# A change to a kernel

A Trainium2 kernel in raw Bass. Each change is traced through the code before it is run; then its result is given, and at the end why.

## The inputs

From the reference program:

~~~python
D_MODEL = 1024
BATCH = 1
SEQ = 256
DEPTH = 2
N_MIXERS = 4
N_MEM = 256
EPS = 1e-6
NEG = -1e30
D_FF = ((8 * D_MODEL // 3 + 255) // 256) * 256
POOL_WINDOWS = (2, 4, 8, 16)
POOL_GROUP = D_MODEL // len(POOL_WINDOWS)
NSA_HEADS = 16
NSA_KV_HEADS = 4
NSA_HEAD_DIM = D_MODEL // NSA_HEADS
NSA_CMP_BLOCK = 32
NSA_CMP_STRIDE = 16
NSA_SEL_BLOCK = 64
NSA_N_SELECT = 16
NSA_WINDOW = 512
NSA_CMP_HIDDEN = 4 * NSA_HEAD_DIM
NSA_Q_BLOCK = 64
NSA_KV_WIDTH = NSA_KV_HEADS * NSA_HEAD_DIM
NSA_FORCE = 1e4
NSA_IN_WIDTH = D_MODEL + 6 * NSA_KV_WIDTH + 3 * NSA_HEADS
GLA_HEADS = 4
GLA_DK = D_MODEL // 2 // GLA_HEADS
GLA_DV = D_MODEL // GLA_HEADS
GLA_GATE_RANK = 16
GLA_TAU = 16.0
GLA_CHUNK = 64
GLA_IN_WIDTH = 2 * GLA_HEADS * GLA_DK + 2 * GLA_HEADS * GLA_DV + GLA_GATE_RANK
CONV_WIDTH = 31
XATTN_HEADS = 4
XATTN_HEAD_DIM = D_MODEL // XATTN_HEADS
F32 = jnp.float32
DEPTH_2 = 1
HEAD_DIM = 64
DIFF_HEADS = 4
DIFF_V_DIM = 2 * HEAD_DIM
DSA_HEADS = 4
DSA_LATENT = 128
def setup_inputs(seed=0):
    out = dict(first_inputs(seed))
    for name, value in second_inputs(seed + 1).items():
        if name != "x":
            out[name + "_2"] = value
    return out
def setup_inputs(seed=0):
    import zlib
    import numpy as np
    out = dict(_drawn_inputs(seed))
    spreads = {}
    factors = {'ffn1_norm': 3.989,
     'mix_norm': 3.039,
     'xattn_norm': 8.0,
     'mem_norm': 8.0,
     'ffn2_norm': 5.268,
     'pool_b': 2.711,
     'norm_mix_2': 4.531,
     'gate_b_2': 8.0,
     'diff_lambda_2': 6.101,
     'diff_subln_2': 8.0,
     'dsa_kv_norm_2': 8.0,
     'norm_mlp_2': 3.582}
    for name, (base, spread) in spreads.items():
        noise = np.random.default_rng([zlib.crc32(name.encode()), seed]).standard_normal(out[name].shape)
        drawn = base * np.exp(spread * noise) if base else spread * noise
        out[name] = __import__('jax').numpy.asarray(drawn.astype(out[name].dtype))
    for name, factor in factors.items():
        out[name] = (out[name] * factor).astype(out[name].dtype)
    return out
~~~

## The kernel

This version passes the check below. Parts that the changes do not touch are left out, as marked.

~~~python
import math
from contextlib import ExitStack
import numpy as np
import concourse.bass as bass
from concourse import mybir
F32 = mybir.dt.float32
F32R = mybir.dt.float32r
ALU = mybir.AluOpType
ACT = mybir.ActivationFunctionType
AX = mybir.AxisListType.X
P = 128
D = 1024
S = 256
T = S // P
KD = D // P
# ... lines 16 to 19 left out
BIG = 3.0e38
# ... lines 21 to 23 left out
N_CMP, CMP_BLOCK, CMP_STRIDE, CMP_HID = 15, 32, 16, 256
COLS = dict(aq=0, ak=512, av=1024, bq=1536, bkv=2048, biq=2176, bik=2432, biw=2464,
            cq=2472, ck=2728, cv=2984, g=3240)
N_BUCKETS, MAX_DISTANCE = 32, 128
# ... lines 28 to 30 left out
C_IDENT, C_FLIP, C_CAUSAL, C_CMP, C_VIS = 0, 128, 256, 512, 544
C_HOT, C_BAND, C_END = 546, 930, 930 + 4 * 384
def constant_table():
# ... lines 34 to 45 left out
    half = N_BUCKETS // 2
    nf = np.maximum(dist, 1).astype(np.float32)
    large = half + (np.log(nf / np.float32(half)) / np.float32(math.log(MAX_DISTANCE / half))
                    * np.float32(N_BUCKETS - half)).astype(np.int32)
    bucket = np.where(dist < half, dist, np.minimum(large, N_BUCKETS - 1))
    bucket = np.where(dist < 0, N_BUCKETS, bucket)
    c[bucket, C_HOT + np.arange(384)] = 1.0
    for w, win in enumerate(POOL_WINDOWS):
        for tile, to in ((0, np.arange(S)), (1, np.arange(P, S))):
# ... lines 55 to 73 left out
def build(nc, A, out):
    ds = bass.ds
    with ExitStack() as ctx:
# ... lines 77 to 85 left out
        aT_hi = sb("aT_hi", [P, KD, S], F32R)
        aT_lo = sb("aT_lo", [P, KD, S], F32R)
        hs = sb("hs", [P, T, 512])
        hT_hi = sb("hT_hi", [P, 4, S], F32R)
        hT_lo = sb("hT_lo", [P, 4, S], F32R)
        gain = sb("gain", [P, 2, D])
        cst = sb("cst", [P, C_HOT])
        area = sb("area", [P, 14000])
        zero = sb("zero", [P, 512], F32R)
        small = sb("small", [P, 68])
        ps = ctx.enter_context(nc.psum_tensor("ps", [P, 8, 512], F32))
        ident = cst[:, C_IDENT:C_IDENT + 128]
        ssq, rstd = small[:, 0:2], small[:, 4:6]
        minus_half = small[:, 6:8]
        col_ss, col_var = small[:, 64:66], small[:, 66:68]
        nmx, den, rec = small[:, 8:14], small[:, 14:20], small[:, 20:26]
# ... lines 102 to 122 left out
        scored, maxed, exped, weighed = sem("scored"), sem("maxed"), sem("exped"), sem("weighed")
        probs_turned, probs_kept, pv_done = sem("probs_turned"), sem("probs_kept"), sem("pv_done")
        o_hi, o_kept = sem("o_hi"), sem("o_kept")
        cmp_scored, cmp_centred, cmp_exped, cmp_weighed = (sem(f"cmp_{n}") for n in ("scored", "centred", "exped", "weighed"))
        cmp_turned, cmp_kept = sem("cmp_turned"), sem("cmp_kept")
        cmp_hid_turned, cmp_hid_kept = sem("cmp_hid_turned"), sem("cmp_hid_kept")
        pos_in, w2_in, gelu_made, cmp_made = (sem(n) for n in ("pos_in", "w2_in", "gelu_made", "cmp_made"))
# ... lines 130 to 142 left out
        qT = area[:, 4096:6144].rearrange("p (k s) -> p k s", k=KD)
# ... lines 144 to 147 left out
        xnf = xn[:, :, :].rearrange("p t n -> p (t n)")
        hsf = hs[:, :, :].rearrange("p t n -> p (t n)")
        Pb = [xnf[:, 512 * b:512 * b + 512] for b in range(4)]
        nmx4, den4, rec4 = small[:, 26:34], small[:, 34:42], small[:, 42:50]
        cross_P = [xnf[:, 256 * b:256 * b + 256] for b in range(4)]
        cross_bank = (2, 3, 6, 7)
        spare = gain[:, 1, :]
        ksT = area[:, 6144:7168].rearrange("p (g s) -> p g s", g=4)
        kwT = area[:, 7168:8192].rearrange("p (g s) -> p g s", g=4)
# ... lines 157 to 160 left out
        nsaP = [area[:, 9344 + 2048 * b:11392 + 2048 * b].rearrange("p (r n) -> p r n", r=4) for b in range(2)]
        nsaPc = [a.rearrange("p (r n) -> p r n", r=4) for a in (area[:, 13440:13952], hsf[:, 512:1024])]
        cmpP = hsf[:, 0:512].rearrange("p (t h n) -> p t h n", t=T, h=NSA_H)[:, :, :, 0:N_CMP]
        cmp_max, cmp_rec = (spare[:, c:c + 32].rearrange("p (t h) -> p t h", t=T) for c in (320, 352))
# ... lines 165 to 171 stand in the diff
        vcmp = spare[0:15, 64:320]
        aTf_hi = aT_hi[:, :, :].rearrange("p k s -> p (k s)")
        aTf_lo = aT_lo[:, :, :].rearrange("p k s -> p (k s)")
        yT = area[:, 0:2048].rearrange("p (k s) -> p k s", k=KD)
# ... lines 176 to 193 left out
        oA = hsf.rearrange("p (t h e) -> p t h e", t=T, h=4)
        PTd = hsf.rearrange("p (h m q) -> p h m q", h=4, m=2)
# ... lines 196 to 198 left out
        Ps = [xnf[:, 256 * b:256 * b + 256] for b in range(4)]
        moba_bias = gain[:, 0, :].rearrange("p (h k) -> p h k", h=4)
        dsa_bias = (xnf[:, 1056:1568].rearrange("p (h k) -> p h k", h=4), bias)
# ... lines 202 to 204 left out
        lat_ss, lat_rstd = small[:, 8:10], small[:, 10:12]
# ... lines 206 to 211 left out
        o_lat, score_part = xnf[:, 1056:1568], xnf[:, 1568:1824]
# ... lines 213 to 218 left out
        work = [xnf[:, 1056:1184], xnf[:, 1184:1440]]
        top8 = [xnf[:, 1824:1832], xnf[:, 1960:1968]]
        subln, kv_gain = xnf[:, 1568:1696], xnf[:, 1832:1960]
# ... lines 222 to 226 left out
        ada_bias = (area[:, 8192:9216], hsf)
        ones = area[:, 13872:14000]
        ssw, root_in, root_out = small[:, 2:4], small[:, 8:12], small[:, 12:16]
# ... lines 230 to 232 left out
        neg_lam, lam2 = small[:, 60:61], small[:, 58:60]
        ss8, var8, rstd8, minus_half8 = (small[:, c:c + 8] for c in (26, 34, 42, 50))
# ... lines 235 to 279 left out
        def _(sp):
# ... lines 281 to 444 left out
            sp.dma_start(cst[:, :], A["constants"][:, 0:C_HOT]).then_inc(const_in, 16)
# ... lines 446 to 453 left out
        def _(pool):
# ... lines 455 to 469 left out
            def load_skew(b):
                pool.dma_start(skew, bass.AP(dist_dram.tensor, 4 * 384 * b, [[1, P], [384, 4], [1, S]])).then_inc(skew_in, 16)
# ... lines 472 to 484 left out
            class Pool:
# ... lines 486 to 591 left out
                def sparse_inputs(self):
# ... lines 593 to 603 left out
                    pool.tensor_tensor(dsa_bias[0], bias[:, :, P:S], sel[0].to_broadcast([P, 4, P]), ALU.add).then_inc(masked, 1)
# ... lines 605 to 618 left out
            pool.memset(minus_half, -0.5).then_inc(pool_step, 1)
# ... lines 620 to 623 left out
        def _(act):
# ... lines 625 to 686 left out
            class Act:
# ... lines 688 to 749 left out
                def ffn(self, w_in, w_out, mem=False, last=False):
# ... lines 751 to 796 left out
                    act.activation(hT_hi[:, 2:4, P:S], hid[:, 1], ACT.Copy).then_inc(hT_hi_made, 1)
# ... lines 798 to 813 left out
                def head(self):
                    stages.next()
                    fresh[0] = False
                    for t in range(T):
                        if t == 0:
                            act.wait_ge(x_half, 2 * x_updates.n - 1)
                            act.activation(hsf, x[:, t, :], ACT.Square, accum_out=ssq[:, t:t + 1]).then_inc(squared, 1)
                        act.wait_ge(squared, c_sq.next())
                        if t:
                            act.wait_ge(x_half, 2 * x_updates.n)
                            act.activation(hsf, x[:, t, :], ACT.Square, accum_out=ssq[:, t:t + 1]).then_inc(squared, 1)
                            act.wait_ge(squared, c_sq.next())
                        act.wait_ge(x_weighed, t + 1)
                        act.activation(hsf, xn[:, t, :], ACT.Square, accum_out=ssw[:, t:t + 1], scale=1.0 / 32).then_inc(squared, 1)
# ... lines 828 to 835 left out
                def query(self, l):
                    enter()
                    def evac(c, b):
                        if c == 0:
                            return act.activation(hs[:, 0, :], ps[:, b, :], ACT.Copy)
                        return act.activation(qT[:, 4:6, :], ps[:, b, :], ACT.Copy, scale=1.0 / 16)
                    def keep_q(c):
                        if c == 0:
                            act.wait_ge(q_turned, l + 1)
                            act.activation(qT[:, 0:2, :], ps[:, half_of_banks(chunk_no.n - 1), :], ACT.Copy, scale=1.0 / 16)\
# ... lines 846 to 848 left out
                def cross_exps(self, u):
                    b = 2 * (u % 4)
                    act.wait_ge(maxed, units.n + u + 1)
                    if u >= 4:
                        act.wait_ge(probs_turned, units.n + u - 3)
                    act.activation(cross_P[u % 4], ps[:, cross_bank[u % 4], 0:S], ACT.Exp, bias=nmx4[:, b:b + 1],
                                   accum_out=den4[:, b:b + 1]).then_inc(exped, 1)
                def cross(self, l):
                    enter()
                    of_values = half_of_banks(chunk_no.n - 1)
                    def keep(u):
                        h, t = u // 2, u % 2
                        act.wait_ge(probs_turned, units.n + u + 1)
                        if h >= 2:
                            act.wait_ge(pv_done, groups.n + h - 1)
                        act.activation(PTc(h)[:, :, t * P:(t + 1) * P],
                                       ps[:, 4 - of_values + u % 2, 0:S].rearrange("p (m q) -> p m q", m=2),
# ... lines 866 to 904 left out
                def nsa_inputs(self):
                    enter()
                    def evac(c, b):
                        if c in (1, 2):
                            return act.activation(qT[:, 4 * c - 4:4 * c - 2, :], ps[:, b, :], ACT.Copy, scale=0.125)
                        if c in (3, 4):
                            return act.drain()
                        if c in (5, 6):
                            return act.activation((ksT, kwT)[c - 5][:, 0:2, :], ps[:, b, :], ACT.Copy)
# ... lines 914 to 924 left out
                def nsa_compress(self):
# ... lines 926 to 929 left out
                    for v in range(2):
                        if v == 0:
                            split(0)
                        done.next(2 * v)
                        act.wait_ge(consumed[2 * v + 1], done.next(2 * v + 1))
                        act.activation(hid_rows[v], ps[0:4 * N_CMP, 4 + v, 0:CMP_HID],
# ... lines 936 to 945 stand in the diff
                    def exps(u):
                        U, t, b = units.n + u, u // 4 % 2, 2 * (u % 4)
                        w = P * (t + 1)
                        act.wait_ge(maxed, U + 1)
                        for j, (c, n) in enumerate(((0, w), (w, w))):
                            last = act.activation(Pb[u % 4][:, c:c + n], Pb[u % 4][:, c:c + n], ACT.Exp, scale=-1.0,
                                                  bias=nmx4[:, b + j:b + j + 1], accum_out=den4[:, b + j:b + j + 1])
                        last.then_inc(exped, 1)
                    def keep(u):
                        gi, t, r = u // 4, u // 4 % 2, u % 4
                        act.wait_ge(probs_turned, units.n + u + 1)
# ... lines 957 to 965 left out
                    def keep_cmp(gi):
                        act.wait_ge(cmp_turned, gi + 1)
                        if gi >= 2:
# ... lines 969 to 980 stand in the diff
                            exps(u + 3)
                        if u % 4 == 2:
                            keep_cmp(u // 4)
# ... lines 984 to 989 left out
                def wide_inputs(self):
                    enter()
                    def evac(c, b):
# ... lines 993 to 1001 left out
                        at = slice(512 * max(c - 1, 0), 512 * max(c - 1, 0) + 512)
                        act.wait_ge(dve_evac, chunk_no.n + 1)
                        return act.activation(bgate[:, :, at], bgate[:, :, at], ACT.Sigmoid)
                    def rectify(c):
                        if c == 7:
                            act.wait_ge(lam_summed, 2)
                            act.activation(lam2, lam2, ACT.Exp).then_inc(lam_made, 1)
# ... lines 1009 to 1022 left out
                def exps(self, u, segs, U, depth=2):
                    b = 2 * (u % depth)
                    act.wait_ge(maxed, U + 1)
                    for j, (c, n) in enumerate(segs):
                        last = act.activation(Pb[u % depth][:, c:c + n], Pb[u % depth][:, c:c + n], ACT.Exp, scale=-1.0,
                                              bias=nmx[:, b + j:b + j + 1], accum_out=den[:, b + j:b + j + 1])
                    last.then_inc(exped, 1)
                def diff(self):
                    enter()
                    def exps(u):
                        w = P * (u % 2 + 1)
                        self.exps(u, ((0, w), (w, w)), units.n + u, depth=3)
                    def keep(u):
                        w = P * (u % 2 + 1)
                        act.wait_ge(probs_turned, units.n + u + 1)
# ... lines 1038 to 1043 left out
                    act.activation(small[:, 62:63], minus_half[:, 0:1], ACT.Exp)
                    exps(0)
                    exps(1)
                    for u in range(8):
                        keep(u)
                        if u + 2 < 8:
                            exps(u + 2)
# ... lines 1051 to 1077 left out
                def sparse_exps(self, u):
                    w = sparse_unit(u)[3]
                    act.wait_ge(maxed, units.n + u + 1)
                    act.activation(Ps[u % 4][:, 0:w], Ps[u % 4][:, 0:w], ACT.Exp, scale=-1.0, bias=nmx[:, u % 4:u % 4 + 1],
                                   accum_out=den[:, u % 4:u % 4 + 1]).then_inc(exped, 1)
                def sparse(self):
# ... lines 1084 to 1086 left out
                    def keep(u):
                        kind, h, t, w = sparse_unit(u)
                        act.wait_ge(probs_turned, units.n + u + 1)
# ... lines 1090 to 1132 left out
                def mlp(self):
# ... lines 1134 to 1164 left out
                    act.activation(hT_hi[:, :, P:S], hid[:, 1], ACT.Copy).then_inc(hT_hi_made, 1)
# ... lines 1166 to 1178 left out
        def _(dve):
# ... lines 1180 to 1199 left out
            def split_half(slot, part):
                if part == 0:
                    dve.wait_ge(hi_ready[slot], uses.next(slot))
                half = slice(1024 * part, 1024 * part + 1024)
# ... lines 1204 to 1261 left out
            class Dve:
# ... lines 1263 to 1313 left out
                def weigh_tile(self, m, t, src, to, modulate=False):
                    dve.wait_ge(rstd_made, 2 * m + t + 1)
                    for c, done_with in enumerate((cols_normed, rows_normed)):
                        half = slice(512 * c, 512 * c + 512)
# ... lines 1318 to 1344 left out
                def ffn(self, w_in, w_out, mem=False, last=False):
# ... lines 1346 to 1408 left out
                    dve.tensor_tensor(hT_lo[:, 2:4, P:S], hid[:, 1], hT_hi[:, 2:4, P:S], ALU.subtract).then_inc(hT_made, 1)
# ... lines 1410 to 1440 left out
                def head(self):
                    stages.next()
                    dve.wait_ge(mod_kept, 4)
                    for t in range(T):
                        dve.wait_ge(rstd_made, 20 + 2 * (t + 1))
                        for c, done_with in enumerate((cols_normed, rows_normed)):
                            half = slice(512 * c, 512 * c + 512)
                            step(dve.scalar_tensor_tensor(out=xn[:, t, half], in0=x[:, t, half], scalar=root_out[:, 2 * t + 1:2 * t + 2],
                                                          in1=gain[:, 1, half], op0=ALU.mult, op1=ALU.mult))
                            dve.tensor_tensor(xn[:, t, half], xn[:, t, half], mod[:, half], ALU.add).then_inc(done_with, 1)
# ... lines 1451 to 1459 left out
                def pool(self):
                    stages.next()
                    def add(t):
                        y = hsf.rearrange("p (c n) -> p c n", c=2)
                        step(dve.tensor_tensor(y, ps[:, 4 + 2 * t:6 + 2 * t, :], pool_s.rearrange("p (c n) -> p c n", c=2), ALU.mult))
                        dve.tensor_tensor(x[:, t, :], x[:, t, :], hsf, ALU.add).then_inc(x_half, 1)
# ... lines 1466 to 1473 left out
                def query(self, l):
                    enter()
                    def evac(c, b):
                        if c == 0:
                            return dve.tensor_copy(hs[:, 1, :], ps[:, b + 1, :])
                        return dve.tensor_scalar(qT[:, 6:8, :], ps[:, b + 1, :].rearrange("p (k n) -> p k n", k=2),
                                                 1.0 / 16, None, ALU.mult)
                    def keep_q(c):
                        if c == 0:
                            dve.wait_ge(q_turned, l + 1)
                            dve.tensor_scalar(qT[:, 2:4, :], ps[:, half_of_banks(chunk_no.n - 1) + 1, :].rearrange("p (k n) -> p k n", k=2),
# ... lines 1485 to 1488 left out
                def cross_top(self, u):
                    dve.wait_ge(scored, units.n + u + 1)
                    dve.tensor_reduce(nmx4[:, 2 * (u % 4):2 * (u % 4) + 1], ps[:, cross_bank[u % 4], 0:S], AX.X, ALU.max, negate=True)                       .then_inc(maxed, 1)
# ... lines 1492 to 1550 left out
                def nsa_inputs(self):
                    enter()
                    def evac(c, b):
                        if c in (1, 2):
                            return dve.tensor_scalar(qT[:, 4 * c - 2:4 * c, :],
                                                     ps[:, b + 1, :].rearrange("p (k n) -> p k n", k=2), 0.125, None, ALU.mult)
                        if c in (3, 4):
# ... lines 1558 to 1560 left out
                            for g in range(4):
                                for a in range(2):
                                    half = slice(64 * a, 64 * a + 64)
                                    src = ps[half, b + g // 2, 256 * (g % 2) + a:256 * (g % 2) + a + 255]
                                    win = bass.AP(src.tensor, src.offset, [list(src.ap[0]), [2, 16], [16, N_CMP]])
                                    last = dve.tensor_tensor(blk[half, v, :, g, :], win,
                                                             posT[half, 16 * v:16 * v + 16].unsqueeze(2)
                                                             .to_broadcast([64, 16, N_CMP]), ALU.add)
                            return last
                        if c in (5, 6):
                            return dve.tensor_copy((ksT, kwT)[c - 5][:, 2:4, :], ps[:, b + 1, :])
# ... lines 1572 to 1575 left out
                    def split_first(c):
                        if c == 5:
                            dve.wait_ge(blk_hi, 1)
                            dve.tensor_tensor(first_lo[:, 0:960], area[:, 9344:10304], first_hi[:, 0:960], ALU.subtract)\
# ... lines 1580 to 1585 stand in the diff
                    dve.wait_ge(aT_hi_made, c_turned.next())
                    dve.tensor_tensor(aTf_lo[:, 960:1920], area[:, 10304:11264], aTf_hi[:, 960:1920], ALU.subtract).then_inc(aT_made, 1)
                    for s in (2, 3, 0, 1):
                        split(s)
                    for v in range(2):
                        done.next(2 * v)
# ... lines 1592 to 1613 stand in the diff
                        dve.wait_ge(exped, units.n + u + 1)
                        step(dve.reciprocal(rec4[:, b:b + 2], den4[:, b:b + 2]))
                        for j in range(2):
                            p = Pb[u % 4][:, w * j:w * j + w]
# ... lines 1618 to 1620 left out
                    def out_lo(gi):
                        g, t = gi // 2, gi % 2
                        dve.wait_ge(o_hi, groups.n + gi + 1)
                        at = (slice(None), slice(2 * g, 2 * g + 2), slice(t * P, (t + 1) * P))
                        dve.tensor_tensor(aT_lo[at], ps[:, 7, 0:256].rearrange("p (j q) -> p j q", j=2),
                                          aT_hi[at], ALU.subtract).then_inc(o_kept, 1)
                    def centre_cmp():
                        mask = cst[:, C_CMP:C_CMP + 32].rearrange("p (t n) -> p t n", t=T)[:, :, 0:N_CMP]
                        dve.wait_ge(cmp_scored, 2)
                        for par in range(2):
                            scores = ps[:, 6 + par, 0:256].rearrange("p (t h n) -> p t h n", t=T, h=NSA_H // 2)[:, :, :, 0:N_CMP]
                            step(dve.tensor_tensor(cmpP[:, :, par::2, :], scores,
                                                   mask.unsqueeze(2).to_broadcast([P, T, NSA_H // 2, N_CMP]), ALU.add))
                        step(dve.tensor_reduce(cmp_max, cmpP, AX.X, ALU.max))
                        dve.tensor_tensor(cmpP, cmpP, cmp_max.unsqueeze(3).to_broadcast(every), ALU.subtract)\
                            .then_inc(cmp_centred, 1)
                    def weigh_cmp():
                        dve.wait_ge(cmp_exped, 1)
                        step(dve.tensor_reduce(cmp_rec, cmpP, AX.X, ALU.add))
                        step(dve.reciprocal(cmp_rec, cmp_rec))
# ... lines 1641 to 1654 stand in the diff
                            out_lo(u // 4 - 1)
                    out_lo(7)
                    units.next(32)
                    groups.next(8)
                    leave()
                def wide_inputs(self):
                    enter()
                    def evac(c, b):
                        if c == 1:
                            dve.tensor_copy(ikT, ps[:, b + 1, 0:S])
# ... lines 1665 to 1702 left out
                def index_sums(self, t):
# ... lines 1704 to 1718 left out
                    step(dve.tensor_tensor(wk, wk, cst[:, C_CAUSAL + S - w:C_CAUSAL + S], ALU.add))
                def index_top(self, t, rounds):
                    for _ in range(rounds):
                        step(dve.max(top8[t], work[t]))
                        step(dve.match_replace(work[t], top8[t], work[t], -BIG))
# ... lines 1724 to 1727 left out
                def diff(self):
                    enter()
                    def top(u):
                        U, h, t, b = units.n + u, u // 2, u % 2, 2 * (u % 3)
                        w = P * (t + 1)
                        dve.wait_ge(scored, U + 1)
                        if u >= 3:
                            dve.wait_ge(probs_turned, U - 2)
                        for j in range(2):
                            last = dve.tensor_tensor_reduce(Pb[u % 3][:, w * j:w * j + w], ps[:, 2 * (u % 3) + j, 0:w],
                                                            bias[:, h, S - w:S], -1.0, BIG, ALU.add, ALU.min,
                                                            nmx[:, b + j:b + j + 1])
                        last.then_inc(maxed, 1)
                    def weigh(u):
                        b, w = 2 * (u % 3), P * (u % 2 + 1)
                        p0, p1 = Pb[u % 3][:, 0:w], Pb[u % 3][:, w:2 * w]
# ... lines 1744 to 1749 left out
                    top(0)
                    top(1)
                    for u in range(8):
                        weigh(u)
                        if u + 2 < 8:
                            top(u + 2)
# ... lines 1756 to 1758 left out
                def sparse_inputs(self):
                    enter()
                    sq = xnf[:, 0:1024]
                    step(dve.tensor_tensor(sq, hsf, hsf, ALU.mult))
# ... lines 1763 to 1771 left out
                    def norm_results(c):
                        if c == 0:
                            dve.wait_ge(powered, 1)
                            o8 = hsf.rearrange("p (u e) -> p u e", u=8)
# ... lines 1776 to 1788 left out
                    def keep_keys(c):
                        if c == 1:
                            dve.wait_ge(branch_kept, 3)
                            dve.tensor_copy(kvT, ps[:, half_of_banks(chunk_no.n + 1), 0:S]).then_inc(kvT_made, 1)
# ... lines 1793 to 1796 left out
                def sparse_top(self, u):
                    kind, h, t, w = sparse_unit(u)
                    dve.wait_ge(scored, units.n + u + 1)
                    if u >= 4:
                        dve.wait_ge(probs_turned, units.n + u - 3)
# ... lines 1802 to 1806 left out
                    dve.tensor_tensor_reduce(Ps[u % 4][:, 0:w], ps[:, sparse_bank[u % 4], 0:w], b, -1.0, BIG, ALU.add, ALU.min,
                                             nmx[:, u % 4:u % 4 + 1]).then_inc(maxed, 1)
# ... lines 1809 to 1865 left out
                def mlp(self):
# ... lines 1867 to 1892 left out
                    dve.tensor_tensor(hT_lo[:, :, P:S], hid[:, 1], hT_hi[:, :, P:S], ALU.subtract).then_inc(hT_made, 1)
                    for s in range(4):
                        done.n[s] += (rounds + 1, rounds + 1, rounds - 1, rounds - 1)[s]
                    def add(t, c):
                        half = slice(512 * c, 512 * c + 512)
# ... lines 1898 to 1923 left out
        def _(pe):
# ... lines 1925 to 1936 left out
            def chunk(pair, n, outs, ready=None, between=None, rows_from=None, half=None):
# ... lines 1938 to 1942 left out
                for j, (kind, *a, o) in enumerate(outs):
                    for k in range(KD):
# ... lines 1945 to 1965 left out
                        if half and j == 0 and k == KD - 1:
                            last.then_inc(half, 1)
# ... lines 1968 to 2001 left out
            class Pe:
# ... lines 2003 to 2064 left out
                def ffn(self, w_in, w_out, mem=False, last=False):
# ... lines 2066 to 2102 left out
                    def turn(i):
                        turn_tile(i, 0, 6, S)
                        turn_tile(i, 1, 6, S).then_inc(hid_turned, 1)
# ... lines 2106 to 2166 left out
                def pool(self):
# ... lines 2168 to 2171 left out
                    for t in range(T):
                        tok = slice(t * P, (t + 1) * P)
# ... lines 2174 to 2181 left out
                def query(self, l):
# ... lines 2183 to 2185 left out
                    def turn_queries():
                        pe.wait_ge(act_evac, chunk_no.n - 1)
                        pe.wait_ge(dve_evac, chunk_no.n - 1)
                        for k in range(4):
                            for t in range(T):
                                c = S * (k % 2) + P * t
# ... lines 2192 to 2198 left out
                def cross_score(self, u):
# ... lines 2200 to 2202 left out
                    for j in range(2):
                        last = pe.matmul(ps[:, cross_bank[u % 4], 0:S], qT[:, 2 * h + j, t * P:(t + 1) * P], kT[:, 2 * h + j, :],
                                         start=j == 0, stop=j == 1)
                    last.then_inc(scored, 1)
                def cross(self, l):
                    stages.next()
                    of_values = half_of_banks(chunk_no.n - 1)
                    def turn(u):
                        U = units.n + u
                        pe.wait_ge(weighed, U + 1)
                        if u >= 2:
                            pe.wait_ge(probs_kept, U - 1)
                        for m in range(2):
                            last = pe.transpose(ps[:, 4 - of_values + u % 2, P * m:P * m + P], cross_P[u % 4][:, P * m:P * m + P], ident)
                        last.then_inc(probs_turned, 1)
                    def values(h):
# ... lines 2219 to 2221 left out
                        for j in range(2):
                            for m in range(2):
                                last = pe.matmul(ps[:, of_values + h % 2, S * j:S * j + S],
# ... lines 2225 to 2242 left out
                def project(self, w, gated=False, part=None):
# ... lines 2244 to 2266 left out
                    chunk(2, 512, rows(bank()), between={(1, 1): sums} if part == 0 else None, half=half_done)
                def nsa_inputs(self):
                    stages.next()
                    chunk(0, 512, rows(bank()), between={(0, 6): self.turn_later}, rows_from=c_turned.n - 4)
                    for c in range(6):
                        b = bank()
                        if c == 2:
                            pe.wait_ge(pos_in, 16)
                            pe.wait_ge(dve_evac, chunk_no.n - 1)
                            pe.transpose(ps[:, b + 2, 0:32], pos_rows, ident[0:32, 0:32])
# ... lines 2277 to 2282 stand in the diff
                    pe.wait_ge(act_evac, chunk_no.n - 1)
                    pe.wait_ge(dve_evac, chunk_no.n - 1)
                    for v in range(2):
                        if v:
                            pe.wait_ge(aT_made, c_turned.next())
                        hi, lo = ((first_hi, first_lo), (aTf_hi, aTf_lo))[v]
                        for j in range(16):
# ... lines 2290 to 2293 left out
                            r = slice(960 * v + 60 * j, 960 * v + 60 * j + n)
                            last = parts(ps[0:n, 4 + v, 0:CMP_HID], hi[:, r], lo[:, r], whi[:, s, c:c + CMP_HID],
                                         wlo[:, s, c:c + CMP_HID], j == 0, j == 15)
                            if j % 8 == 7:
                                last.then_inc(consumed[s], 1)
                    pe.wait_ge(act_evac, chunk_no.n)
                    pe.wait_ge(dve_evac, chunk_no.n)
# ... lines 2301 to 2334 stand in the diff
                        if u >= 2:
                            pe.wait_ge(probs_kept, U - 1)
                        for m in range(2 * (t + 1)):
                            last = pe.transpose(ps[:, 4 + u % 2, P * m:P * m + P], Pb[u % 4][:, P * m:P * m + P], ident)
                        last.then_inc(probs_turned, 1)
                    def values(gi):
# ... lines 2341 to 2345 left out
                        terms = [(vcmp[:, 64 * g:64 * g + 64], nsaPc[gi % 2][0:N_CMP])]
# ... lines 2347 to 2350 left out
                        for n, (v, probs) in enumerate(terms):
                            for half in range(2):
                                last = pe.matmul(ps[64 * half:64 * half + 64, 7, 0:256], v, probs[:, half::2, :],
                                                 start=n == 0, stop=n == len(terms) - 1, skip_group_check=True)
                        last.then_inc(pv_done, 1)
                    def turn_cmp(gi):
                        g, t = gi // 2, gi % 2
                        pe.wait_ge(cmp_weighed, 1)
                        if gi:
                            pe.wait_ge(cmp_kept, gi)
# ... lines 2361 to 2367 stand in the diff
                            last = pe.matmul(ps[:, 6 + h % 2, c:c + N_CMP], qT[half, h // 2, t * P:(t + 1) * P],
# ... lines 2369 to 2379 stand in the diff
                        turn(2 * p + 1)
                        if p % 2:
                            turn_cmp(p // 2)
                        elif p:
# ... lines 2384 to 2389 left out
                def wide_inputs(self):
                    stages.next()
                    pe.wait_ge(mod_kept, 6)
                    def index_scores(t):
                        w = P * (t + 1)
                        for h in range(8):
                            r = slice(32 * (h % 4), 32 * (h % 4) + 32)
# ... lines 2397 to 2400 left out
                    for c in range(10):
                        b = bank()
                        if c == 1:
                            chunk(2, 392, [("T", P * j, P, ps[:, b, S * j:S * j + S]) for j in range(2)]
                                  + [("T", 256, P, ps[:, b + 1, 0:S])]
# ... lines 2406 to 2419 left out
                def turn_bias(self, b):
                    pe.wait_ge(skew_in, 16 * (b + 1))
                    for j in range(2):
                        last = pe.matmul(ps[:, 6 + j, :], cst[:, C_FLIP:C_FLIP + P], skew[:, 2 * j:2 * j + 2, :],
                                         start=True, stop=True)
                    last.then_inc(bias_turned, 1)
                def diff(self):
                    enter()
                    def score(u):
                        h, t = u // 2, u % 2
                        if u >= 3:
                            pe.wait_ge(maxed, units.n + u - 2)
                        for j in range(2):
                            half = slice(64 * j, 64 * j + 64)
                            last = pe.matmul(ps[:, 2 * (u % 3) + j, 0:P * (t + 1)], aqT[half, h, t * P:(t + 1) * P],
                                             akT[half, h, 0:P * (t + 1)], start=True, stop=True)
                        last.then_inc(scored, 1)
# ... lines 2437 to 2445 left out
                    def turn(u):
# ... lines 2447 to 2450 left out
                        for m in range(u % 2 + 1):
                            last = pe.transpose(ps[:, 6, P * m:P * m + P], Pb[u % 3][:, P * m:P * m + P], ident)
                        last.then_inc(probs_turned, 1)
# ... lines 2454 to 2464 left out
                def sparse_inputs(self):
# ... lines 2466 to 2469 left out
                    def turn_results():
                        pe.wait_ge(branch_kept, 1)
                        for h in range(4):
                            for t in range(T):
                                c = S * (h % 2) + P * t
# ... lines 2475 to 2495 left out
                def sparse_score(self, u):
                    kind, h, t, w = sparse_unit(u)
                    if u >= 4:
                        pe.wait_ge(maxed, units.n + u - 3)
# ... lines 2500 to 2504 left out
                    pe.matmul(ps[:, sparse_bank[u % 4], 0:w], q, k, start=True, stop=True).then_inc(scored, 1)
                def sparse(self):
# ... lines 2507 to 2509 left out
                    def turn(u):
# ... lines 2511 to 2516 left out
                        last.then_inc(probs_turned, 1)
# ... lines 2518 to 2555 left out
                def merge(self):
                    stages.next()
                    pe.wait_ge(maxed, units.n)
# ... lines 2559 to 2698 left out
~~~

## The check

Each version is built for the chip and then run in the instruction-level simulator with its race detector on. The run must end, and the outputs must be finite and agree with the reference within bounds. A version can fail by a data race, a semaphore race, a deadlock, NaN or inf, wrong values, a read of memory that it has not written, or a refusal by the build. The simulator fills memory that was never written with NaN and refuses most reads of bytes that still belong to an earlier tile.

## Change 1, to the kernel above

~~~diff
--- before.py
+++ after.py
@@ -165,7 +165,7 @@
         pos_rows, posT = hsf[0:32, 0:128], hsf[:, 128:160]
         hidT = hsf[:, 160:400].rearrange("p (v h n) -> p v h n", v=2, h=2)
         first_hi, first_lo = (a[:, :, :].rearrange("p k s -> p (k s)") for a in (hT_hi, hT_lo))
-        hid_rows = [xnf[0:4 * N_CMP, 256 * v:256 * v + 256] for v in range(2)]
+        hid_rows = [hsf[0:4 * N_CMP, 512 + 256 * v:768 + 256 * v] for v in range(2)]
         w2k = hsf[:, 400:656].rearrange("p (h n) -> p h n", h=2)
         w2v = hsf[:, 656:784].rearrange("p (h n) -> p h n", h=2)
         kcT = spare[:, 0:60]
@@ -936,10 +936,11 @@
                                        ACT.Gelu_apprx_tanh).then_inc(gelu_made, 1)
                         if v == 0:
                             split(1)
+                    act.activation(small[:, 62:63], minus_half[:, 0:1], ACT.Exp)
                     act.wait_ge(cmp_made, 1)
-                    act.activation(kcT, ps[:, 2, 0:60], ACT.Copy)
+                    act.activation(kcT, ps[:, 4, 0:60], ACT.Copy)
                     act.wait_ge(cmp_made, 2)
-                    act.activation(vcmp, ps[0:15, 3, 0:256], ACT.Copy)
+                    act.activation(vcmp, ps[0:15, 5, 0:256], ACT.Copy)
                     leave()
                 def nsa_attend(self):
                     enter()
@@ -969,12 +970,11 @@
                             act.wait_ge(pv_done, groups.n + gi - 1)
                         act.activation(nsaPc[gi % 2][0:N_CMP], ps[0:N_CMP, 6, :].rearrange("p (r q) -> p r q", r=4), ACT.Copy)\
                            .then_inc(cmp_kept, 1)
-                    act.activation(small[:, 62:63], minus_half[:, 0:1], ACT.Exp)
                     exps(0)
                     exps(1)
+                    exps(2)
                     act.wait_ge(cmp_centred, 1)
                     act.activation(cmpP, cmpP, ACT.Exp).then_inc(cmp_exped, 1)
-                    exps(2)
                     for u in range(32):
                         keep(u)
                         if u + 3 < 32:
@@ -1580,6 +1580,17 @@
                                .then_inc(blk_lo, 1)
                     chunks(8, evac, range(3, 7), after=split_first)
                     leave()
+                def nsa_top(self, u):
+                    U, t, b = units.n + u, u // 4 % 2, 2 * (u % 4)
+                    w = P * (t + 1)
+                    dve.wait_ge(scored, U + 1)
+                    if u >= 4:
+                        dve.wait_ge(probs_turned, U - 3)
+                    for j in range(2):
+                        last = dve.tensor_tensor_reduce(Pb[u % 4][:, w * j:w * j + w], ps[:, u % 4, w * j:w * j + w],
+                                                        cst[:, C_CAUSAL + S - w:C_CAUSAL + S], -1.0, BIG, ALU.add, ALU.min,
+                                                        nmx4[:, b + j:b + j + 1])
+                    last.then_inc(maxed, 1)
                 def nsa_compress(self):
                     enter()
                     dve.tensor_scalar(gates[:, 0, 0:48:3], gates[:, 0, 0:48:3], cst[:, C_VIS:C_VIS + 1], None, ALU.mult)
@@ -1592,22 +1603,13 @@
                         done.next(2 * v + 1)
                     for v in range(2):
                         dve.wait_ge(cmp_hid_turned, v + 1)
-                        dve.tensor_copy(hidT[:, v], ps[:, v, 0:P].rearrange("p (h n) -> p h n", h=2)[:, :, 0:4 * N_CMP])\
+                        dve.tensor_copy(hidT[:, v], ps[:, 6 + v, 0:P].rearrange("p (h n) -> p h n", h=2)[:, :, 0:4 * N_CMP])\
                            .then_inc(cmp_hid_kept, 1)
+                    for u in range(2):
+                        self.nsa_top(u)
                     leave()
                 def nsa_attend(self):
                     enter()
-                    def top(u):
-                        U, t, b = units.n + u, u // 4 % 2, 2 * (u % 4)
-                        w = P * (t + 1)
-                        dve.wait_ge(scored, U + 1)
-                        if u >= 4:
-                            dve.wait_ge(probs_turned, U - 3)
-                        for j in range(2):
-                            last = dve.tensor_tensor_reduce(Pb[u % 4][:, w * j:w * j + w], ps[:, u % 4, w * j:w * j + w],
-                                                            cst[:, C_CAUSAL + S - w:C_CAUSAL + S], -1.0, BIG, ALU.add, ALU.min,
-                                                            nmx4[:, b + j:b + j + 1])
-                        last.then_inc(maxed, 1)
                     def weigh(u):
                         t, b = u // 4 % 2, 2 * (u % 4)
                         w, h = P * (t + 1), 4 * (u // 8) + u % 4
@@ -1641,14 +1643,13 @@
                         step(dve.tensor_tensor(cmp_rec, cmp_rec, gates[:, :, 0::3], ALU.mult))
                         dve.tensor_tensor(cmpP, cmpP, cmp_rec.unsqueeze(3).to_broadcast(every), ALU.mult).then_inc(cmp_weighed, 1)
                     every = [P, T, NSA_H, N_CMP]
-                    top(0)
-                    top(1)
-                    centre_cmp()
-                    top(2)
+                    self.nsa_top(2)
                     for u in range(32):
                         weigh(u)
                         if u + 3 < 32:
-                            top(u + 3)
+                            self.nsa_top(u + 3)
+                        if u == 0:
+                            centre_cmp()
                         if u == 1:
                             weigh_cmp()
                         if u % 4 == 2 and u > 4:
@@ -2277,6 +2278,18 @@
                         chunk(2 - 2 * (c % 2), 512, turned(b))
                     b = bank()
                     chunk(2, 48, [("N", t, 0, 256, ps[:, b + t, 0:256]) for t in range(T)])
+                def score_pair(self, p):
+                    g, t, k = p // 4, p // 2 % 2, p % 2
+                    w = P * (t + 1)
+                    if p >= 2:
+                        pe.wait_ge(maxed, units.n + 2 * p - 2)
+                    for c, keys in ((0, ksT), (w, kwT)):
+                        for e in range(2):
+                            half = slice(64 * e, 64 * e + 64)
+                            last = pe.matmul(ps[:, (2 * p + e) % 4, c:c + w], qT[half, 2 * g + k, t * P:(t + 1) * P],
+                                             keys[half, g, 0:w], start=True, stop=True)
+                            if c:
+                                last.then_inc(scored, 1)
                 def nsa_compress(self):
                     stages.next()
                     pe.wait_ge(blk_lo, 1)
@@ -2301,34 +2314,23 @@
                     for v in range(2):
                         pe.wait_ge(gelu_made, v + 1)
                         for h in range(2):
-                            last = pe.transpose(ps[:, v, 64 * h:64 * h + 60], hid_rows[v][:, P * h:P * h + P],
+                            last = pe.transpose(ps[:, 6 + v, 64 * h:64 * h + 60], hid_rows[v][:, P * h:P * h + P],
                                                 ident[0:60, 0:60])
                         last.then_inc(cmp_hid_turned, 1)
+                        self.score_pair(v)
                     pe.wait_ge(w2_in, 48)
                     pe.wait_ge(cmp_hid_kept, 1)
                     for h in range(2):
-                        last = pe.matmul(ps[:, 2, 0:60], w2k[:, h, :], hidT[:, 0, h, :], start=h == 0, stop=h == 1)
+                        last = pe.matmul(ps[:, 4, 0:60], w2k[:, h, :], hidT[:, 0, h, :], start=h == 0, stop=h == 1)
                     last.then_inc(cmp_made, 1)
                     pe.wait_ge(cmp_hid_kept, 2)
                     for g in range(4):
                         for h in range(2):
-                            last = pe.matmul(ps[0:N_CMP, 3, 64 * g:64 * g + 64], hidT[:, 1, h, N_CMP * g:N_CMP * g + N_CMP],
+                            last = pe.matmul(ps[0:N_CMP, 5, 64 * g:64 * g + 64], hidT[:, 1, h, N_CMP * g:N_CMP * g + N_CMP],
                                              w2v[:, h, :], start=h == 0, stop=h == 1)
                     last.then_inc(cmp_made, 1)
                 def nsa_attend(self):
                     enter()
-                    def score_pair(p):
-                        g, t, k = p // 4, p // 2 % 2, p % 2
-                        w = P * (t + 1)
-                        if p >= 2:
-                            pe.wait_ge(maxed, units.n + 2 * p - 2)
-                        for c, keys in ((0, ksT), (w, kwT)):
-                            for e in range(2):
-                                half = slice(64 * e, 64 * e + 64)
-                                last = pe.matmul(ps[:, (2 * p + e) % 4, c:c + w], qT[half, 2 * g + k, t * P:(t + 1) * P],
-                                                 keys[half, g, 0:w], start=True, stop=True)
-                                if c:
-                                    last.then_inc(scored, 1)
                     def turn(u):
                         U, t = units.n + u, u // 4 % 2
                         pe.wait_ge(weighed, U + 1)
@@ -2361,7 +2363,6 @@
                         for r in range(4):
                             last = pe.transpose(ps[0:N_CMP, 6, P * r:P * r + P], cmpP[:, t, 4 * g + r, :], ident)
                         last.then_inc(cmp_turned, 1)
-                    score_pair(0)
                     for t in range(T):
                         for h in range(NSA_H):
                             half, c = slice(64 * (h % 2), 64 * (h % 2) + 64), 16 * (NSA_H // 2 * t + h // 2)
@@ -2369,11 +2370,10 @@
                                              kcT[half, N_CMP * (h // 4):N_CMP * (h // 4) + N_CMP], start=True, stop=True)
                             if t == T - 1 and h >= NSA_H - 2:
                                 last.then_inc(cmp_scored, 1)
-                    score_pair(1)
                     keep_clock(8, 4)
                     for p in range(16):
                         if p + 2 < 16:
-                            score_pair(p + 2)
+                            self.score_pair(p + 2)
                         if p == 15:
                             keep_clock(4, 0)
                         turn(2 * p)
~~~

### Trace

1. Hunks in order.
 - `hid_rows` moves from `xnf[0:60, 256v:256v+256]` to `hsf[0:60, 512+256v:768+256v]`.
 - ACT `nsa_compress`: the one-column Exp on `small[:, 62:63]` is added, and the kcT and vcmp evacuations read banks 4 and 5 instead of 2 and 3.
 - ACT `nsa_attend`: that Exp goes, and `exps(2)` moves ahead of the `cmp_centred` wait.
 - DVE: `top` becomes the method `nsa_top`; `hidT` copies read banks 6 and 7; `nsa_top(0)` and `nsa_top(1)` run at the end of compress; in attend `nsa_top(2)` comes first and `centre_cmp` runs after `weigh(0)` and `nsa_top(3)`.
 - PE: `score_pair` becomes a method. Compress transposes into banks 6+v, runs `score_pair(v)` after each, and puts the second-layer matmuls in banks 4 and 5. Attend drops pairs 0 and 1.

2. New place of `hid_rows`. `hs` is `[P, T, 512]` with T = 2, so `hsf` has 1024 columns. For v=0 the rows take columns 512 to 767, partitions 0 to 59; for v=1 they take 768 to 1023. The upper limit is in bounds. Which other names cover those columns during compress?
 - `pos_rows, posT`: 0 to 159.
 - `hidT = hsf[:, 160:400]`: 160 to 399.
 - `w2k = hsf[:, 400:656]`: 400 to 655.
 - `w2v = hsf[:, 656:784]`: 656 to 783.
 So `hid_rows[0]` covers w2k columns 512 to 655 and w2v columns 656 to 767, and `hid_rows[1]` covers w2v columns 768 to 783, all on partitions 0 to 59. The diff leaves both w2 names unchanged. In the old version the rows were in `xn`, a different tensor, and had no overlap with w2.

3. Are the lives of those bytes separated? The w2 weights arrive under `w2_in`, and PE waits `pe.wait_ge(w2_in, 48)` after both transposes, then reads `w2k[:, h, :]` and `w2v[:, h, :]`. For h=0, w2k is 400 to 527; for h=1, 528 to 655. The h=1 block lies wholly inside `hid_rows[0]`'s columns on partitions 0 to 59. The gelu write is `act.activation(hid_rows[v], ps[0:4 * N_CMP, 4 + v, 0:CMP_HID], ...)`. Its printed wait is `act.wait_ge(consumed[2 * v + 1], done.next(2 * v + 1))`, which is about PE having used the first-layer weights. No printed ACT line waits for `w2_in`, and no printed PE line waits for it before the increment of `consumed`.

4. Can the loads be ordered with the gelu write from the other side? The issuing lines of the three w2 DMAs are left out. A safe order would need them to be issued only after `cmp_hid_turned` reaches 2, because PE still reads `hid_rows[v]` in its transposes. The diff adds no such wait to any queue, and the old layout, with the rows in `xn`, gave no reason for one. Two ordinary cases follow.
 - Loads in flight or issued without a tie to gelu: the DMA write and the ACT write hit the same bytes with nothing between them. The Trainium skill's DMA page makes the full completion count the only sign that the data has landed, and only PE is seen to wait for it, later than the gelu.
 - Loads known to have landed before gelu: the activations overwrite 60 partitions of the weights, and kcT and vcmp come out wrong.
 Only a hidden wait on the transposes would rescue the layout.

5. PSUM in compress. Does bank 4 get rewritten before gelu has read it? The kcT matmul waits `cmp_hid_kept` 1, which follows `cmp_hid_turned` 1, which follows `gelu_made` 1. Bank 5 is used after `cmp_hid_kept` 2, hence after `gelu_made` 2. Both are ordered. Banks 6 and 7 and banks 0 to 3 are taken after PE's `act_evac` and `dve_evac` waits at `chunk_no.n`, which cover the preceding chunk outputs.

6. Early scores. Pair 0 writes banks 0 and 1, pair 1 banks 2 and 3, with no `maxed` wait since p < 2; the old kcT and vcmp use of 2 and 3 has gone. `nsa_top(0)` waits `scored` at units.n+1 and `nsa_top(1)` at units.n+2; both come from pair 0, issued before `w2_in`. They write `Pb[0]` and `Pb[1]`, xn columns 0 to 1023. The old `hid_rows` occupied 0 to 511 there, and removing it is what makes this early write free of a clash with the transposes.

7. Attend, is there a cycle? DVE: `nsa_top(2)` uses pair 1, already issued. `weigh(0)` waits `exped` 1, and ACT runs `exps(0)`, `exps(1)`, `exps(2)` on `maxed` 1 to 3 without needing `cmp_centred`. `nsa_top(3)` uses pair 1. `centre_cmp` waits `cmp_scored` 2, issued by PE before the loop. ACT then meets `cmp_centred`, and `weigh_cmp` at u=1 meets `cmp_exped`. PE pair 2 at p=0 waits `maxed` units.n+2, and `turn(0)` waits `weighed`, given by `weigh(0)`. At u=1, `nsa_top(4)` waits `probs_turned` units.n+1, from `turn(0)`. A middle trip, p=8: pair 10 waits for 18 maxima, while DVE can reach unit 17 after `weigh(14)`. Last, `nsa_top(31)` at u=28 needs `probs_turned` 28, from `turn(27)`, after `weigh(27)`. No loop closes.

8. Bytes of `cmpP` (hsf 0 to 511) overlap hidT and part of w2k. `centre_cmp` follows `cmp_scored`, issued by PE behind the second-layer matmuls; the skill says matmuls complete in program order. Banks 6 and 7 are rewritten by the compressed scores after `cmp_hid_kept` 2, so the DVE copies are done.

9. Weighing. The reordered scoring, the bank moves and the `maxed` counts hold. The certain defect is the shared storage of the gelu rows and the second-layer weights. With no visible order between the w2 transfers and the gelu writes, an unordered write pair on `hs` should be reported first. If the hidden load were already ordered ahead of gelu, the symptom would be wrong compressed keys and values instead. The forecast is a data race on hsf columns 512 to 783.

Verdict before the run: it fails with a data race (chance of passing: 6 in 100).

### Result

The version failed with a data race.

~~~text
RaceCondition: Single-core race (core 0)
WRITE(hs) without proper synchronization with prior op WRITE(hs) that updates w2_in to 16, but this WRITE only waited on w2_in >= 0. The prior op is SDMA packets on SWDGE queue 0 (qPoolDynamic) engines 0,1,2,3,4,5,6,7,8,9,10,11,12,13,14,15 (#40 on engine 0).
Prior Instruction I-1154 :  PL DMACopy out=[dt.float32@hs_set+400:[[1024, 128], [128, 2], [1, 64]]] in=[dt.float32@in_nsa_cmp_w2_set:[[64, 128], [8192, 2], [1, 64]]] queue=qPoolDynamic mode=Copy oob_is_err=True cce_op=AluOpType.bypass single_packet=False ant_dge_precooked=False  update:S[w2_in]+=16
Current Instruction I-1886 : ACT Activation wait:S[consumed1]>=44 out=[dt.float32@hs_set+512:[[1024, 60], [1, 256]]] in=[dt.float32@ps_set+2048:[[4096, 60], [1, 256]], 0, 1, 0] func=ActivationFunctionType.Gelu_apprx_tanh  update:S[gelu_made]++1
~~~

## Trying a fix

Steps 2 to 4 found it: I-1154's `w2_in` load fills `w2k` from hs+400, and Gelu I-1886 writes hs+512 with only `consumed1`>=44 awaited. `hid_rows` needs storage outside the weights; `Pb[3]` is first written after pair 1.

~~~diff
--- before.py
+++ after.py
@@ -166,5 +166,5 @@
         hidT = hsf[:, 160:400].rearrange("p (v h n) -> p v h n", v=2, h=2)
         first_hi, first_lo = (a[:, :, :].rearrange("p k s -> p (k s)") for a in (hT_hi, hT_lo))
-        hid_rows = [hsf[0:4 * N_CMP, 512 + 256 * v:768 + 256 * v] for v in range(2)]
+        hid_rows = [xnf[0:4 * N_CMP, 1536 + 256 * v:1792 + 256 * v] for v in range(2)]
         w2k = hsf[:, 400:656].rearrange("p (h n) -> p h n", h=2)
         w2v = hsf[:, 656:784].rearrange("p (h n) -> p h n", h=2)
~~~

The rows end at xn column 2047 and leave `hs` to the weights. The early maxima write columns 0 to 1023. `nsa_top(3)`, the first writer of 1536 to 2047, waits for pair 1, which PE issues after both transposes. The risk is a left-out name on those xn columns, or a second race hidden by this one; the printed bank reuse looks ordered, so a pass is likely. Chance of passing: 85 in 100.

The patched version passed the check.

The run confirms that the rows at xn columns 1536 to 2047 pass the check. It ran on no chip. The patch cures the fault by separate storage and gives up no overlap. That the columns were free of left-out names was a guess. "The early maxima write columns 0 to 1023" is false: with w = 128 they write 0 to 255 and 512 to 767. `nsa_top(3)` writes only 1536 to 1791; `nsa_top(7)` first writes the rest.

## Why change 1 failed

The rule comes from the message and the code: a DMA's write and a write to the same bytes by an engine that did not issue the DMA need an ordering wait. Before the change the rows lay in `xn`, so the w2 loads needed no order against the gelu writes or the transposes.

A chip is harmed too (not run): if the load lands first, gelu overwrites weights on 60 partitions; if it lands between gelu and the transposes, it overwrites the hidden rows.

The trace in hindsight. The forecast was right, for the right cause: steps 2 and 3 decided it.

Step 6 is false in "removing it is what makes this early write free of a clash with the transposes". DVE waits `cmp_hid_turned` up to 2 before `nsa_top(0)`, so those writes already follow both transposes. It is also false in "xn columns 0 to 1023", as the first try was.

Step 4 is false in asking that all three loads wait until "`cmp_hid_turned` reaches 2". The w2k columns meet only `hid_rows[0]`, so 1 suffices for them; only w2v reaches into `hid_rows[1]`.

Step 4 also rested on the left-out DMA issue lines. The message settles the first load: it is on the Pool queue, with no ordering before the gelu. The patched version needs none.

To carry over. When scratch moves into a buffer that also receives prefetched weights, list every name on the new columns. Check that each DMA into them starts after the scratch's last read, or that its data has landed and has been used for the last time before the scratch's first write. A wait that only puts the load before the scratch's write would end the race but lose the weights.
